# A change to a kernel

A Trainium2 kernel in Tile. Each change is traced through the code before it is run; then its result is given, and at the end why.

## The inputs

From the reference program:

~~~python
D_MODEL = 1024
BATCH = 1
SEQ = 512
DEPTH = 1
DN_HEADS = 4
DN_HEAD_DIM = 128
DN_WIDTH = DN_HEADS * DN_HEAD_DIM
CONV_WIDTH = 4
CHUNK = 64
SWA_HEADS = 8
SWA_KV_HEADS = 2
SWA_GROUP = SWA_HEADS // SWA_KV_HEADS
SWA_HEAD_DIM = 64
SWA_WIDTH = SWA_HEADS * SWA_HEAD_DIM
SWA_KV_WIDTH = SWA_KV_HEADS * SWA_HEAD_DIM
WINDOW = 128
MIX_WIDTH = DN_WIDTH + SWA_WIDTH
IN_SIZES = (3 * DN_WIDTH, DN_WIDTH, DN_HEADS, DN_HEADS, SWA_WIDTH, SWA_KV_WIDTH, SWA_KV_WIDTH)
IN_COLS = sum(IN_SIZES)
N_EXPERTS = 32
TOP_K = 4
D_FF = D_MODEL
SWIGLU_ALPHA = 1.702
SWIGLU_LIMIT = 7.0
MOE_BLOCK = 128
EPS = 1e-6
NEG = -1e30
kernel_name = 'hybrid_deltanet_swa_moe_adaln'
_drawn_inputs = setup_inputs
def setup_inputs(seed: int = 0) -> dict:
    key = jax.random.key(seed)
    ks = jax.random.split(key, 24)
    L = DEPTH
    def nrm(k, shape, scale):
        return jax.random.normal(k, shape, jnp.float32) * scale
    dt = jnp.exp(jax.random.uniform(ks[8], (L, DN_HEADS), jnp.float32,
                                    math.log(1e-3), math.log(1e-1)))
    return {
        'x': nrm(ks[0], (BATCH, SEQ, D_MODEL), 1.0),
        'c': nrm(ks[1], (BATCH, D_MODEL), 1.0),
        'w_ada': nrm(ks[2], (L, D_MODEL, 6 * D_MODEL), 0.5 * D_MODEL ** -0.5),
        'b_ada': nrm(ks[3], (L, 6 * D_MODEL), 0.02),
        'norm1_w': 1.0 + nrm(ks[4], (L, D_MODEL), 0.02),
        'w_in': nrm(ks[5], (L, D_MODEL, IN_COLS), D_MODEL ** -0.5),
        'conv_w': nrm(ks[6], (L, CONV_WIDTH, 3 * DN_WIDTH), CONV_WIDTH ** -0.5),
        'a_log': jnp.log(jax.random.uniform(ks[7], (L, DN_HEADS), jnp.float32, 1.0, 16.0)),
        'dt_bias': dt + jnp.log(-jnp.expm1(-dt)),
        'dn_norm_w': 1.0 + nrm(ks[9], (L, DN_HEAD_DIM), 0.02),
        'q_norm_w': 1.0 + nrm(ks[10], (L, SWA_HEAD_DIM), 0.02),
        'k_norm_w': 1.0 + nrm(ks[11], (L, SWA_HEAD_DIM), 0.02),
        'sinks': nrm(ks[12], (L, SWA_HEADS), 1.0),
        'w_out': nrm(ks[13], (L, MIX_WIDTH, D_MODEL), MIX_WIDTH ** -0.5),
        'norm2_w': 1.0 + nrm(ks[14], (L, D_MODEL), 0.02),
        'w_router': nrm(ks[15], (L, D_MODEL, N_EXPERTS), D_MODEL ** -0.5),
        'b_router': nrm(ks[16], (L, N_EXPERTS), 0.01),
        'w_up': nrm(ks[17], (L, N_EXPERTS, D_MODEL, 2 * D_FF), D_MODEL ** -0.5),
        'b_up': nrm(ks[18], (L, N_EXPERTS, 2 * D_FF), 0.01),
        'w_down': nrm(ks[19], (L, N_EXPERTS, D_FF, D_MODEL), D_FF ** -0.5),
        'b_down': nrm(ks[20], (L, N_EXPERTS, D_MODEL), 0.01),
    }
def setup_inputs(seed=0):
    import zlib
    import numpy as np
    out = dict(_drawn_inputs(seed))
    spreads = {}
    factors = {'norm1_w': 5.3,
     'dn_norm_w': 6.733,
     'q_norm_w': 8.0,
     'k_norm_w': 8.0,
     'sinks': 44.136,
     'norm2_w': 11.554,
     'b_router': 21.733,
     'b_up': 48.695,
     'b_down': 177.061}
    for name, (base, spread) in spreads.items():
        noise = np.random.default_rng([zlib.crc32(name.encode()), seed]).standard_normal(out[name].shape)
        drawn = base * np.exp(spread * noise) if base else spread * noise
        out[name] = jnp.asarray(drawn.astype(out[name].dtype))
    for name, factor in factors.items():
        out[name] = (out[name] * factor).astype(out[name].dtype)
    return out
~~~

## The kernel

This version passes the check below. Parts that the changes do not touch are left out, as marked.

~~~python
from collections import defaultdict
from contextlib import ExitStack, nullcontext
import numpy as np
import concourse.bass as bass
import concourse.tile as tile
from concourse import mybir
from concourse._compat import with_exitstack
F32 = mybir.dt.float32
F32R = mybir.dt.float32r
I32 = mybir.dt.int32
U32 = mybir.dt.uint32
AF = mybir.ActivationFunctionType
OP = mybir.AluOpType
AX = mybir.AxisListType
PSUM = bass.MemoryType.PSUM
DRAM = bass.MemoryType.DRAM
P = 128
D = 1024
T = 512
NT = T // P
KT = D // P
NE = 32
TOPK = 4
EPS = 1e-6
BIG = 1e33
RING = 3
RING2 = 9
RING3 = 3
RINGE = 1
OVQ = 17
THEN = 4
RINGS = {"w": RING2 - 1, "x": 1, "r": RING, "v": RING3 - 1, "vy": 1, "e": RINGE, "n": 1, "z": 1}
# ... lines 33 to 39 stand in the diff
CAP = 640
OVER = 128
SW = 256
NSTAT = 1
NB = [4] + [7, 5, 5, 4, 4, 4] + [3] * 9 + [2] * 14 + [1] * 2
NBMAX = max(NB)
SEQ = [4, 2, 3, 2, 4, 2, 2, 2, 3, 3, 3, 2, 4, 5, 2, 4, 3, 2, 2, 3, 2, 7, 2, 3, 3, 2, 5, 2, 2, 3, 1, 1]
ORDER = []
for _n in SEQ:
    ORDER.append(next(_r for _r in range(NE) if NB[_r] == _n and _r not in ORDER))
def _bonus(e):
    return np.where(e < NSTAT, 100000 * (NSTAT - e), 0)
LASTING = ("ID", "I64", "IOTA", "JADD64", "CAPR", "PIDX")
def _constants():
    p = np.arange(P)
    q = p % 64
    c64 = np.arange(64)
    same = (p[:, None] // 64) == (p[None, :] // 64)
    rel = p[:, None] + 128 - np.arange(256)[None, :]
    parts = [
        ("ID", p[:, None] == p[None, :]),
        ("USTR", same & (p[:, None] > p[None, :])),
        ("UINC", same & (p[:, None] <= p[None, :])),
        ("U64", q[:, None] <= c64[None, :]),
        ("ST64", q[:, None] < c64[None, :]),
        ("I64", q[:, None] == c64[None, :]),
        ("HPM", (p[:, None] // 64) == np.arange(2)[None, :]),
    ]
    for i in range(6):
        b = 1 << i
        m = ((q[:, None] // b) % 2 == 0) & ((c64[None, :] // b) == (q[:, None] // b + 1))
        parts.append((f"LV{i}", -m.astype(np.float32) if i == 0 else m))
    parts += [
        ("LT", p[:, None] < p[None, :]),
        ("IOTA", np.broadcast_to(np.arange(SW)[None, :], (P, SW))),
        ("TOKT", p[:, None] + P * np.arange(NT)[None, :] - T),
        ("JADD64", (p[:, None] // 64)),
        ("JROW32", 4 * (T + 64 * np.arange(2)[None, :] + p[:, None] % 32) + p[:, None] // 32),
        ("JROW64", 2 * (T + 64 * np.arange(2)[None, :] + p[:, None] % 64) + p[:, None] // 64),
        ("ROWT", T + p[:, None]),
        ("ISC", p[:, None] // 32 % 2 == np.arange(2)[None, :]),
        ("PIDX", p[:, None] % NE),
        ("KROW", np.broadcast_to((NE - 1 - np.arange(NE) + _bonus(np.arange(NE)))[None, :], (P, NE))),
        ("KCOL", (NE - 1 - p % NE + _bonus(p % NE))[:, None]),
        ("CAPR", np.broadcast_to((32 * np.asarray(NB))[None, :], (P, NE))),
        ("RELM", np.where((rel >= 0) & (rel < 128), rel, BIG)),
    ]
    off, cols, n = {}, [], 0
    parts.sort(key=lambda q: q[0] not in LASTING)
    for name, a in parts:
        a = np.asarray(a, np.float32)
        off[name] = (n, a.shape[1])
        n += a.shape[1]
        cols.append(a)
    return np.ascontiguousarray(np.concatenate(cols, axis=1)), off
CST, COFF = _constants()
NLAST = sum(COFF[_n][1] for _n in LASTING)
def _ap(t, offset, dims):
    return bass.AP(tensor=t.tensor, offset=t.offset + offset, ap=[list(d) for d in dims])
class Flow:
    LAT = {"P": 0.12, "V": 0.2, "S": 0.2, "G": 0.2, "D": 2.5, "N": 0.0}
    SWITCH = {"Pr": 0.37, "P": 0.1}
    def __init__(self, depth):
        self.depth, self.taken, self.back = depth, defaultdict(int), defaultdict(list)
        self.free, self.done, self.tasks, self.now, self.kind, self.hold = defaultdict(float), {}, [], 0.0, "Pr", False
    def mark(self, *key):
        self.done[key] = self.now
    def give(self, *tags):
        for t in tags:
            self.back[t].append(self.now)
    def add(self, prio, gen):
        t = [prio, len(self.tasks), self.now, None, gen]
        self.tasks.append(t)
        self.step(t)
    def step(self, t):
        t[3] = next(t[4], None)
        while t[3] is not None and not isinstance(t[3][0], str):
            if not all(k in self.done for k in t[3]):
                return
            t[2] = max([t[2]] + [self.done[k] for k in t[3]])
# ... lines 120 to 168 left out
def layer_kernel(ctx: ExitStack, tc: tile.TileContext, A, out, probe=None):
    nc = tc.nc
    V, S, G, TE = nc.vector, nc.scalar, nc.gpsimd, nc.tensor
# ... lines 172 to 176 left out
    const = ctx.enter_context(tc.tile_pool(name="const", bufs=1))
# ... lines 178 to 184 left out
    ce = early.enter_context(tc.tile_pool(name="ce", bufs=1, reuse_waits="tile"))
# ... lines 186 to 198 left out
    def pool_of(tag):
        return {"z": mz, "h": mh, "oS": mo, "kv": mo}.get(tag, mf if tag in ("x", "cv", "sv", "hh") else me)
    def big(tag, name, bufs):
        return pool_of(tag).tile([P, 2048], F32, name=name, tag=tag, bufs=bufs)
    def wk(tag, name, bufs, n=T):
        return pool_of(tag).tile([P, n], F32, name=name, tag=tag, bufs=bufs)
# ... lines 205 to 214 left out
    rows0 = wk("cv", "rows0", 4, P)[:8]
    rows = wk("cv", "rows", 4, P)[:24]
# ... lines 217 to 221 left out
    for i in range(NT):
        t = wk("x", "xt", 4, D)
        nc.sync.dma_start(t, x_rows[i * P:(i + 1) * P])
        xt.append(t)
    rows2 = wk("cv", "rows2", 4, P)[:51]
# ... lines 227 to 239 left out
    TAGS = {"cv": 4, "hu": 3, "act": 3, "aT": 4}
# ... lines 241 to 245 left out
    def rsqrt_exact(out_, in_, eps, scale, tmp):
        V.tensor_scalar(in_, in_, scale, eps, op0=OP.mult, op1=OP.add)
        S.activation(out_, in_, AF.Ln)
        S.activation(out_, out_, AF.Exp, scale=-0.5)
        V.tensor_tensor(tmp, out_, out_, op=OP.mult)
        V.scalar_tensor_tensor(tmp, tmp, -0.5, in_, op0=OP.mult, op1=OP.mult)
        V.scalar_tensor_tensor(out_, tmp, 1.5, out_, op0=OP.add, op1=OP.mult)
# ... lines 253 to 258 left out
    state = {}
    def behind(late, early):
        tc.add_manual_dep(late.ins, early.ins.name,
# ... lines 262 to 276 left out
        V.tensor_scalar(cact, cact, 1.0, None, op0=OP.add)
# ... lines 278 to 281 left out
    hT = [wk("h", "hT", 8) for _ in range(KT)]
# ... lines 283 to 288 left out
        for hf in range(2):
# ... lines 290 to 294 left out
        for hf in range(2):
# ... lines 296 to 315 left out
    wth += [wk("kv", "wth", 2, D)[:, :776] for _ in range(2)] + [wk("x", "wth", 4, D)[:, :776] for _ in range(2)]
# ... lines 317 to 333 left out
    def modulate(k):
        V.tensor_tensor(sc1[:, :, k], pm[:, 2 * k:2 * k + 2], cols[:, 16:32].rearrange("p (r k) -> p r k", r=2)[:, :, k], op=OP.add)
        V.scalar_tensor_tensor(a1[:, k:k + 1], sc1[:, 1, k:k + 1], 1.0, cols[:, 8 + k:9 + k], op0=OP.add, op1=OP.mult)
        hm[k] = wk("cv", "hm", 4)
# ... lines 338 to 342 left out
    def win_half(t, lo, hf, eng):
        hs = slice(D * hf, D * hf + D)
        h, l = split(t[:, hs], wk("x", "wih", 4, D), lo[:, hs], eng)
# ... lines 346 to 354 left out
    with tc.manual_schedule(engines={nc.vector.engine, nc.scalar.engine, nc.tensor.engine}):
        for k in range(KT + 1):
# ... lines 357 to 364 left out
            if k:
                hx.append(low(hm[k - 1], hi, wk("h", "hl", 8), V))
# ... lines 367 to 382 left out
    flow = Flow({"a": 2, "d": 3, "s": 2, "o": 1, "cv": 4, "sv": 2, "x": 4, "r": 3, "m": 7, "L0": 1, "L1": 1, "lp": 6, "room": 2, "kv": 2, "sm": 2,
                 "qS": 2, "on": 2})
    def tv(n):
        return 0.17 + 0.00105 * n
# ... lines 387 to 399 left out
    def gates():
        yield "V", 0.6, "cv"
        gt = wk("cv", "gt", 4)[0:8]
# ... lines 403 to 407 left out
        flow.give("cv")
# ... lines 409 to 421 left out
        V.scalar_tensor_tensor(xa, xa, 0.0, mn, op0=OP.max, op1=OP.add)
        V.scalar_tensor_tensor(gb[:, :, 0, :], xa, -1.0, bc(ea[:, None, :], [P, NT, 4]), op0=OP.mult, op1=OP.mult)
        V.tensor_scalar(be, be, 1.0, None, op0=OP.add)
# ... lines 425 to 453 left out
    def sigmoid(a, e):
# ... lines 455 to 460 left out
        yield "V", tv(T)
        V.scalar_tensor_tensor(e, a, 0.0, e, op0=OP.min, op1=OP.subtract)
        yield "S", ts(T)
        S.activation(e, e, AF.Exp)
    def win(c0):
# ... lines 466 to 469 left out
        for hf in range(2):
            hs = slice(D * hf, D * hf + D)
            yield "S", ts(D), "x"
            h = wk("x", "wih", 4, D)
            high(t[:, hs], h)
            eng = "VG"[hf]
            yield (eng, (tv if hf == 0 else tg_)(D)) + (("r",) if hf == 0 else ())
# ... lines 477 to 493 left out
    def conv_end(a, ct, dst, key):
        def tap(i):
            return cols[:, 32 + 12 * i + ct:33 + 12 * i + ct]
        yield "S", ts(T), "cv"
        y = wk("cv", "cv", 4)
        S.activation(y, a, AF.Copy, scale=tap(3))
        for s in (1, 2, 3):
            yield "V", tv(T)
            V.scalar_tensor_tensor(y[:, s:], a[:, :T - s], tap(3 - s), y[:, s:], op0=OP.mult, op1=OP.add)
        flow.give("a")
        yield "N", 0.0, "cv"
        e = wk("cv", "sg", 4)
        yield from sigmoid(y, e)
        yield CONV_END, (tg_ if CONV_END == "G" else tv)(T)
        (G if CONV_END == "G" else V).tensor_tensor(dst, y.rearrange("p (n c) -> p n c", c=64), e.rearrange("p (n c) -> p n c", c=64), op=OP.mult)
        flow.give("cv", "cv")
        flow.mark(*key)
    def conv(p, name, c0, prio):
        ct = c0 // P
        dst = None
        for j in range(2):
            a = yield from project(c0, j)
            if j == 0:
                if name == "q":
                    dst = qT[:, p]
                else:
                    yield "N", 0.0, "kv"
                    dst = kTv[name, p] = wk("kv", name + "T", 2, D).rearrange("p (n e c) -> p n e c", n=8, e=2)
            flow.add(prio, conv_end(a, ct + j, dst[:, :, j, :], ("head", name, p, j)))
        flow.give("x", "x", "r")
    def gate_end(a, h):
        yield "N", 0.0, "cv"
        e = wk("cv", "sg", 4)
        yield from sigmoid(a, e)
        yield "V", tv(T)
        V.scalar_tensor_tensor(state["zT"][:, h, :], a, cols[:, 80:81], e, op0=OP.mult, op1=OP.mult)
        flow.give("a", "cv")
        flow.mark("z", h)
    def gate(p, prio):
        yield [("values", 2, 1)]
        if p == 0:
            state["zT"] = big("z", "zT", 2).rearrange("p (h t) -> p h t", t=T)
# ... lines 536 to 543 left out
    def late_loads():
        spare = [t[:, D * q:D * q + D] for t in (oSt, state["LL"]) for q in range(2)]
# ... lines 546 to 552 left out
    def late(r):
# ... lines 554 to 569 left out
        yield ("V", tv(256)) + (() if r == 5 else ("sv",))
        m = g2s if r == 5 else wk("sv", "mod", 2)[:, 0:256]
# ... lines 572 to 580 left out
        flow.mark("late", r)
# ... lines 582 to 586 left out
    rt = ce.tile([P, NT, 10], F32, name="rt")
    qS, po = {}, {}
    def newton(out_, in_, eps, scale, tmp):
        yield "V", 0.15
        V.tensor_scalar(in_, in_, scale, eps, op0=OP.mult, op1=OP.add)
# ... lines 592 to 595 left out
        V.tensor_tensor(tmp, out_, out_, op=OP.mult)
        V.scalar_tensor_tensor(tmp, tmp, -0.5, in_, op0=OP.mult, op1=OP.mult)
        V.scalar_tensor_tensor(out_, tmp, 1.5, out_, op0=OP.add, op1=OP.mult)
    def swa_norms():
        for i in range(NT):
            for a, h0, h1 in ((0, 0, 8), (512, 8, 10)):
                n = 64 * (h1 - h0)
                yield "S", ts(n), "sv"
                sq = wk("sv", "swsq", 2)[:, :n]
                S.activation(sq, swt[i // 2][:, i % 2, a:a + n], AF.Square)
                yield "V", tv(n)
                V.tensor_reduce(ssq[:, i, h0:h1], sq.rearrange("p (h d) -> p h d", d=64), axis=AX.X, op=OP.add)
                flow.give("sv")
        yield from newton(rq[:, :, 0:8], ssq[:, :, 0:8], 64 * EPS, 1.0, rt[:, :, 0:8])
        yield from newton(rq[:, :, 8:10], ssq[:, :, 8:10], EPS, 1.0 / 64, rt[:, :, 8:10])
        flow.mark("norms")
    def swa_heads(i):
# ... lines 613 to 615 left out
        yield "V", tv(T), "sv", "sv"
        qn = wk("sv", "qn", 2)
        V.tensor_tensor(qn.rearrange("p (j kv d) -> p kv j d", kv=2, d=64), qk[:, 0:8].rearrange("p (kv j) d -> p kv j d", kv=2),
                        bc(rq[:, i, 0:8].rearrange("p (kv j) -> p kv j", kv=2)[:, :, :, None], [P, 2, 4, 64]), op=OP.mult)
        yield "V", tv(P)
        kn = wk("sv", "kn", 2)
# ... lines 622 to 631 left out
        yield "V", tv(T)
# ... lines 633 to 635 left out
        yield "V", tv(P)
# ... lines 637 to 639 left out
    def swa_weights(i, kv):
        yield [("heads", i), ("late", 5)]
# ... lines 642 to 644 left out
        L = state["LL"][:, 1024 * kv:1024 * kv + 1024].rearrange("p (h k) -> p h k", k=256)
        yield "N", 0.0, f"L{kv}", "sm"
        for jj in range(2):
# ... lines 648 to 652 left out
            for j in range(2):
                h = 2 * jj + j
                yield "V", tv(w)
# ... lines 656 to 658 left out
        state["qS", i] = state.get(("qS", i), 0) + 1
        if state["qS", i] == 2:
            flow.give("qS")
        mx, nm, den, es = (me.tile([P, 4], F32, name=f"sm{q}") for q in range(4))
        yield "V", tv(4 * w) + 0.3
# ... lines 664 to 674 left out
        V.tensor_tensor(den, den, es, op=OP.add)
# ... lines 676 to 682 left out
    def swa_values(i, kv):
        yield [("weights", i, kv)] + ([("values", i, 0)] if kv else [])
        L = state["LL"][:, 1024 * kv:1024 * kv + 1024].rearrange("p (h k) -> p h k", k=256)
        kts = range(0 if i else 1, 2)
        for kt in kts:
# ... lines 688 to 695 left out
            pT = wk("sv", "pT", 2)
# ... lines 697 to 704 left out
        if kv:
            yield "V", tv(T)
# ... lines 707 to 725 left out
    def lengths(p):
# ... lines 727 to 730 left out
        for z, name in enumerate("kq"):
            for j in range(2):
                yield [("head", name, p, j)]
                src = qT[:, p] if z else kTv["k", p]
                yield "S", ts(T), "cv"
                sq = wk("cv", "sq", 4)
# ... lines 737 to 743 left out
                flow.give("cv")
# ... lines 745 to 756 left out
        V.tensor_scalar(rqp, rqp, EPS, float(P), op0=OP.add, op1=OP.mult)
        flow.give("d")
        flow.mark("rq", p)
    def decay(p):
# ... lines 761 to 789 left out
        for z, name in enumerate("kq"):
# ... lines 791 to 799 left out
            if z:
                yield "V", tv(M)
                V.tensor_tensor(flat(aq[p]), pk, flat(aq[p]), op=OP.mult)
            else:
                yield "V", tv(M), "m"
# ... lines 805 to 810 left out
    def turned(p):
        yield [("rk", p)]
        if p == 0:
            state["vv"] = big("l", "vv", 3)
        rkd, nk = nrm[:, 3, p], nrm[:, 1, p]
        Vt[p] = state["vv"][:, 1024 * p:1024 * p + 1024].rearrange("p (n e) -> p n e", e=P)
# ... lines 817 to 821 left out
        for name in "kv":
            yield [("head", name, p, 0), ("head", name, p, 1)]
            src = kTv[name, p]
            for hf in range(2):
# ... lines 826 to 831 left out
                yield "V", tv(T)
                if name == "k":
                    V.tensor_tensor(Kg[p][:, ns], pv, col3(egc[:, p, ns], 4, P), op=OP.mult)
                    yield "V", tv(T)
# ... lines 836 to 844 left out
    def levels(p):
        for i in range(1, 6):
# ... lines 847 to 850 left out
            BT = state["BT", p, i] = mat("BT")
# ... lines 852 to 863 left out
    def again(p, i, X):
        state["XT"] = yield from flipped(X, "XT")
        flow.mark("XT", p, i)
    def inverse(p):
        yield [("A", p)]
        yield "V", tv(M), "m"
        XT = mat("XT")
        V.tensor_tensor(XT, Am[p], LV[0], op=OP.mult)
        yield "V", tv(M)
        V.tensor_tensor(XT, XT, I64, op=OP.add)
# ... lines 874 to 880 left out
        for i in range(1, 6):
# ... lines 882 to 884 left out
            BT = state["BT", p, i]
# ... lines 886 to 899 left out
            yield "V", tv(M), "m"
# ... lines 901 to 903 left out
            if i < 5:
                yield "V", tv(M), "m"
# ... lines 906 to 908 left out
                X = X2
            flow.give("m", "m")
            XT = XT2
        XTs[p] = XT
        flow.mark("X", p)
        see(f"aq{p}", flat(aq[p]))
        yield [("tm", "v", p), ("tm", "k", p)]
        na = nrm[:, 2, p]
        for hf in range(2):
            yield "P", 0.9, "d"
            pu = bank("d", "ps_u")
            for n in range(4):
                for hp in range(2):
                    o = slice(64 * hp, 64 * hp + 64)
                    TE.matmul(pu[o, P * n:P * n + P], lhsT=XT[o, 4 * hf + n, :], rhs=Vt[p][o, 4 * hf + n, :],
                              start=True, stop=True)
            ns = slice(4 * hf, 4 * hf + 4)
            yield "V", tv(T)
            V.scalar_tensor_tensor(Vt[p][:, ns], pu.rearrange("p (n e) -> p n e", e=P), -1.0, col3(na[:, ns], 4, P),
                                   op0=OP.mult, op1=OP.mult)
            flow.give("d")
        see(f"u{p}", Vt[p].rearrange("p n e -> p (n e)"))
        if p == 0:
            state["wT"] = big("l", "wT", 3).rearrange("p (h t) -> p h t", t=T)
        wT = state["wT"]
        for hp in range(2):
            yield "P", 1.9, "d"
            pw = bank("d", "ps_w")
            o = slice(64 * hp, 64 * hp + 64)
            for n in range(8):
                TE.matmul(pw[:, 64 * n:64 * n + 64], lhsT=Kg[p][o, n, :], rhs=XT[o, n, :], start=True, stop=True)
            yield "S", ts(T)
            S.copy(wT[:, 2 * p + hp, :], pw)
            flow.give("d")
        flow.give("m")
        flow.mark("in", p)
    bcv, wo, y1 = {}, [], [[None, None] for _ in range(NT)]
    g2p = const.tile([P, 512], F32, name="g2p")
    h2d = dram.tile([ROWS, D], F32, name="h2d")
    ted = dram.tile([2 * NE * CAP, 1], F32, name="ted")
    sums = const.tile([P, 2, NT, NE], F32, name="sums")
    gsa, ohs = sums[:, 0], sums[:, 1]
    oha = kS.rearrange("p (i k e) -> p i k e", k=TOPK, e=NE)
    slots = const.tile([P, NT, 3, TOPK], F32, name="slots")
    ten = const.tile([P, SW], F32, name="ten")
    def modulation(*names):
        gm = big("hh", "gm", 2)
        for q, n in enumerate(names):
            r = ("g1", "s2", "a2", "g2").index(n)
            yield [("late", r + 2)]
            bcv[n] = gm[:, D * q:D * q + D]
            yield "D&", 1.5
            nc.sync.dma_start(bcv[n], bc(modd[r:r + 1], [P, D]))
            flow.mark(n)
    def loads():
        yield [("win", 1792, 1)]
        for jj in range(2):
            yield "D&", 2.9, "r"
            t = slot("wos").rearrange("p (j n) -> p j n", n=D)
            for kv in range(2):
                nc.sync.dma_start(t[64 * kv:64 * kv + 64],
                                  w_out[0, 512 + 256 * kv + 128 * jj:512 + 256 * kv + 128 * jj + 128].rearrange("(j d) n -> d j n", d=64))
            wo.extend([t[:, 0], t[:, 1]])
        flow.mark("wos")
        yield [("zmm", 0), ("zmm", 1)]
        for i in range(NT):
            for hf in range(2):
                y1[i][hf] = wk("h", "y1", 8)
                yield "D&", 0.75
                nc.sync.dma_start(y1[i][hf], x_rows[P * i:P * i + P, 512 * hf:512 * hf + 512])
            flow.mark("y1", i)
            if i == 0:
                yield from modulation("g1", "s2")
        yield "D&", 2.9, "r"
        wd_ = w_out[0, 0:512].rearrange("(j d) n -> j d n", d=P)
        t = slot("wod").rearrange("p (j n) -> p j n", n=D)
        nc.sync.dma_start(t, wd_[0:2].rearrange("j d n -> d j n"))
        wo.extend([t[:, 0], t[:, 1]])
        for j in (2, 3):
            yield "D&", 1.5, "kv"
# ... lines 989 to 995 stand in the diff
        zero = wk("x", "zero", 4, D)
        V.memset(zero, 0.0)
        nc.sync.dma_start(h2d[T:ROWS], zero[:ROWS - T])
        nc.sync.dma_start(out[T:ROWS], zero[:ROWS - T])
        flow.give("x")
        yield "D&", 0.5, "x"
        fix = wk("x", "fix", 4, D)
# ... lines 1003 to 1008 stand in the diff
        for q in range(3):
            nc.sync.dma_start(bdx[NE * q:NE * q + NE], A["b_down"][0])
        state["bdr"] = bdr = bdh.bitcast(F32R)
        yield "V", tv(D)
        V.tensor_tensor(bdx, bdx, bcv["g2"][:3 * NE], op=OP.mult)
        yield "S", ts(D)
        S.copy(bdr, bdx)
        yield "G", tg_(D)
# ... lines 1017 to 1028 stand in the diff
            a = None
            for j in range(4):
                yield ("P", 0.86) + (("a",) if j == 0 else ())
                if a is None:
                    a = bank("a", "ps_y")
                TE.matmul(a, lhsT=oS[:, j, P * i:P * i + P], rhs=wo[j][:, 512 * hf:512 * hf + 512], start=(j == 0), stop=(j == 3))
            yield "V", tv(T), "cv"
            tmp = wk("cv", "yt", 4)
            V.tensor_tensor(tmp, a, bcv["g1"][:, 512 * hf:512 * hf + 512], op=OP.mult)
            flow.give("a")
            yield "G", tg_(T)
            yv = y1[i][hf]
            G.tensor_tensor(yv, yv, tmp, op=OP.add)
            flow.give("cv")
        flow.mark("yS", i)
    def out_delta(i):
        yield [("wod",), ("yS", i), ("oT", 2 * i + 1)]
        for hf in range(2):
            a = None
            for j in range(4):
                yield ("P", 0.86) + (("a",) if j == 0 else ())
                if a is None:
                    a = bank("a", "ps_y")
                TE.matmul(a, lhsT=state["oT"][:, j, P * i:P * i + P], rhs=wo[4 + j][:, 512 * hf:512 * hf + 512],
# ... lines 1053 to 1062 stand in the diff
    def table(i, s0, pay, sels):
        pay = pay.rearrange("p (k c e) -> p k c e", k=TOPK, c=2)
        yield "V", 0.7
        V.tensor_tensor(pay[:, :, 0], oha[:, i], bc(slots[:, i, 2, :, None], k3), op=OP.mult)
        V.tensor_tensor(pay[:, :, 1], oha[:, i], bc(slots[:, i, 1, :, None], k3), op=OP.mult)
        sel = []
        for k2 in range(2):
            yield "V", 0.8
            sel.append(sels[k2]().rearrange("p (k s) -> p k s", k=2))
            for k in (2 * k2, 2 * k2 + 1):
                if s0:
                    V.tensor_scalar(sel[k2][:, k % 2], C("IOTA"), float(s0), slots[:, i, 0, k:k + 1], op0=OP.add, op1=OP.is_equal)
                else:
                    V.tensor_scalar(sel[k2][:, k % 2], C("IOTA"), slots[:, i, 0, k:k + 1], None, op0=OP.is_equal)
        def sum_(psum):
            for k in range(TOPK):
                TE.matmul(psum[64 * (k % 2):64 * (k % 2) + 64], lhsT=pay[:, k].rearrange("p c e -> p (c e)"), rhs=sel[k // 2][:, k % 2],
                          start=(k < 2), stop=(k >= 2))
        return pay, sum_
    def router_bias():
        yield [("wr",), ("s2",)]
        s2c = ce.tile([P, KT], F32, name="s2c")
        state["sb"] = sb = ce.tile([P, NE], F32, name="sb")
        yield "P", 0.9, "s"
        pb = bank("s", "ps_sb")
        for k in range(KT):
            TE.matmul(pb[:, k:k + 1], lhsT=bcv["s2"][:, P * k:P * k + P], rhs=ident[:, 0:1], start=True, stop=True)
        yield "V", 0.15
        V.tensor_copy(s2c, pb[:, 0:KT])
        flow.give("s")
        yield "P", 0.9, "s"
        pb = bank("s", "ps_sb")
        for k in range(KT):
            TE.matmul(pb[:, 0:NE], lhsT=bc(s2c[:, k:k + 1], [P, P]), rhs=state["wr"][:, k, :], start=(k == 0), stop=(k == KT - 1))
        yield "V", 0.15
        V.tensor_tensor(sb, pb[:, 0:NE], small[:, 16:48], op=OP.add)
        flow.give("s")
        flow.mark("bias")
    def second_norm(i, ssb, h2):
        for hf in range(2):
            yield [("y", i, hf)]
            yield "S", ts(T) + 0.2, "s"
            S.activation(bank("s", "junk"), y1[i][hf], AF.Square, accum_out=ssb[:, hf:hf + 1])
            flow.give("s")
        yield "V", 0.12
        V.tensor_tensor(ssb[:, 0:1], ssb[:, 0:1], ssb[:, 1:2], op=OP.add)
        yield from newton(ssb[:, 2:3], ssb[:, 0:1], EPS, 1.0 / D, ssb[:, 3:4])
        flow.mark("rstd", i)
        yield [("h2T", i)]
        for hf in range(2):
            hs = slice(512 * hf, 512 * hf + 512)
            yield "V", tv(T)
            V.scalar_tensor_tensor(h2[:, hs], h2[:, hs], ssb[:, 2:3], bcv["s2"][:, hs], op0=OP.mult, op1=OP.add)
        yield "S", 0.1
        S.dma_start(h2d[P * i:P * i + P], h2)
        flow.give("x")
        see(f"h2_{i}", h2)
        flow.mark("h2", i)
    spare = []
    def rooms():
        yield [("oT", 7)]
        if "room" not in state:
            state["room"] = True
            t = big("z", "room", 2)
            spare.extend([[t[:, 512 * q:512 * q + 512] for q in (0, 1)], [t[:, 512 * q:512 * q + 512] for q in (2, 3)]])
        yield "N", 0.0, "room"
        return spare.pop(0)
    def leave(room):
        spare.append(room)
        flow.give("room")
    def route(i):
        xm = y1[i]
        yield [("y", i, 0), ("wr",), ("a2",)] + [("route", i - 2)] * (i > 1)
        yield "N", 0.0, "cv"
        rt = wk("cv", "rt", 4)
        pay, t3, lTs = rt[:, 0:256], rt[:, 0:P].rearrange("p (k e) -> p k e", e=NE), rt[:, P:2 * P]
        cuts = {"at": 256}
        for n, w in (("lo", NE), ("v8", 8), ("g4", 8), ("ss", 4), ("i4", 4)):
            a = cuts["at"]
            cuts[n], cuts["at"] = rt[:, a:a + w], a + w
        lo, v8, g4, ssb, i4 = (cuts[n] for n in ("lo", "v8", "g4", "ss", "i4"))
        oh = oha[:, i]
        yield "N", 0.0, "x"
        h2 = wk("x", "h2", 4, D)
        flow.add(PR["rt"] - 0.2 * i if i < NT - 1 else PR["norm"], second_norm(i, ssb, h2))
        room = yield from rooms()
        h2T = []
        for hf in range(2):
            hs = slice(512 * hf, 512 * hf + 512)
            yield [("y", i, hf)]
            yield "V", tv(T)
            V.tensor_tensor(h2[:, hs], xm[hf], bcv["a2"][:, hs], op=OP.mult)
            yield "P", 0.55, "s"
            pt = bank("s", "ps_h2T")
            for k in range(4):
                TE.transpose(pt[:, P * k:P * k + P], h2[:, 512 * hf + P * k:512 * hf + P * k + P], ident)
            yield "S", ts(T)
            t = room[hf]
            S.copy(t, pt)
            flow.give("s")
            h2T.append(t)
        flow.mark("h2T", i)
        wr = state["wr"]
        tag = "od"[i % 2]
        yield "P", 1.0, tag
        pr = bank(tag, "ps_rt")
        lgT, pos, pte = pr[:, 2 * NE:2 * NE + P], pr[:, NE:2 * NE], pr[:, SW:2 * SW]
        lg = pr[:, 0:NE]
        for z in range(2):
            for q in range(4):
                k = 2 * q + z
                TE.matmul(lgT[NE * q:NE * q + NE], lhsT=wr[:, k, :], rhs=h2T[k // 4][:, P * (k % 4):P * (k % 4) + P],
                          start=(z == 0), stop=(z == 1))
        leave(room)
        yield "V", 0.25
        V.tensor_copy(lTs, lgT)
        yield "P", 0.2
        for q in range(2):
            TE.matmul(lg, lhsT=lTs, rhs=C("I64", NE * q, NE * q + NE), start=(q == 0), stop=(q == 1))
        ix = ce.tile([P, 8], U32, name="ix", bufs=2)
        si4 = ce.tile([P, TOPK], I32, name="si4", bufs=2)
        yield [("rstd", i), ("bias",)]
        yield "V", 1.0
        V.scalar_tensor_tensor(lo, lg, ssb[:, 2:3], state["sb"], op0=OP.mult, op1=OP.add)
        V.max(v8, lo)
        V.max_index(ix, v8, lo)
        V.tensor_copy(i4, ix[:, 0:4])
        V.tensor_tensor(oh, bc(C("IOTA")[:, None, 0:NE], k3), bc(i4[:, :, None], k3), op=OP.is_equal)
        V.tensor_reduce(ohs[:, i], oh.rearrange("p k e -> p e k"), axis=AX.X, op=OP.add)
        V.tensor_scalar(g4[:, 4:5], v8[:, 0:1], -1.0, None, op0=OP.mult)
        flow.mark("chosen", i)
        yield "P", 0.2
        for q in range(i):
            TE.matmul(pos, lhsT=bc(one, [P, P]), rhs=ohs[:, q], start=(q == 0), stop=False)
        TE.matmul(pos, lhsT=C("LT"), rhs=ohs[:, i], start=(i == 0), stop=True)
        S.activation(g4[:, 0:4], v8[:, 0:4], AF.Exp, bias=g4[:, 4:5], accum_out=g4[:, 5:6])
        yield "V", 1.0
        V.reciprocal(g4[:, 5:6], g4[:, 5:6])
        V.tensor_scalar(slots[:, i, 1], g4[:, 0:4], g4[:, 5:6], None, op0=OP.mult)
        V.tensor_tensor(t3, oh, bc(pos[:, None, :], k3), op=OP.mult)
        V.tensor_reduce(slots[:, i, 0], t3, axis=AX.X, op=OP.add)
        V.tensor_copy(si4, slots[:, i, 0])
        V.tensor_scalar(si4, si4, P - 1, None, op0=OP.bitwise_and)
        V.tensor_scalar(slots[:, i, 2], si4, -1.0, C("TOKT", i, i + 1), op0=OP.mult, op1=OP.add)
        flow.add(PR["ten"][i], tabled(i, pay, pte, tag))
    def tabled(i, pay, pte, tag):
        room = yield from rooms()
        pay, sum_ = yield from table(i, 0, pay, [lambda: room[0], lambda: room[1]])
        yield "P", 1.5
        sum_(pte)
# ... lines 1213 to 1219 stand in the diff
        flow.mark("ten", i)
        yield [("h2", i)]
        flow.give(tag, "cv")
        flow.mark("route", i)
    stores = []
    def finish(i):
        yield [("route", i), ("bd",), ("g2",)]
        xm = y1[i]
        see(f"gs{i}", gsa[:, i])
        yield "V", 0.4, "sv"
        fin = wk("sv", "fin", 2)
        gs = fin[:, 0:3 * NE].rearrange("p (c e) -> p c e", e=NE)
        V.tensor_copy(gs[:, 0:3:2].bitcast(F32R), bc(gsa[:, i, None], [P, 2, NE]))
        V.tensor_tensor(gs[:, 1].bitcast(F32R), gsa[:, i], gs[:, 0], op=OP.subtract)
        gT = fin[:3 * NE, P:2 * P].bitcast(F32R)
        yield "P", 0.12, "s"
        pg = bank("s", "ps_gT")
        TE.transpose(pg[:3 * NE, 0:P], fin[:, 0:3 * NE], ident)
        yield "S", 0.3
        S.copy(gT, pg[:3 * NE, 0:P])
        flow.give("s")
        for hf in range(2):
            yield "Pr", 0.44, "s"
            pb = bank("s", "ps_bd")
            TE.matmul(pb, lhsT=gT, rhs=state["bdr"][:, 512 * hf:512 * hf + 512], start=True, stop=True)
            yield "V", tv(T)
            yv = xm[hf]
            V.tensor_tensor(yv, yv, pb, op=OP.add)
            flow.give("s")
            if i < NT - 1:
                yield "S", 0.35
            stores.append(S.dma_start(out[P * i:P * i + P, 512 * hf:512 * hf + 512], yv))
        flow.give("sv")
    def recur():
        yield [("in", 0), ("in", 1)] + [("late", r) for r in range(2, 6)] + [("values", 3, 1)]
        once.close()
        state["ml2"] = ml2 = early.enter_context(tc.tile_pool(name="ml2", bufs=2, reuse_waits="tile"))
        state["oT"] = big("z", "oT", 2).rearrange("p (h t) -> p h t", t=T)
        Sst = None
        for n in range(8):
            vn = ml2.tile([P, 2, P], F32, name="vn", bufs=3)
            ch = slice(64 * n, 64 * n + 64)
            if n:
                yield "P", 0.65, "d"
                pw = bank("d", "ps_ws")
                for p in range(2):
                    for hp in range(2):
                        TE.matmul(pw[64 * hp:64 * hp + 64, P * p:P * p + P], lhsT=state["wT"][:, 2 * p + hp, ch],
                                  rhs=Sst[:, 2 * p + hp, :], start=True, stop=True)
                for p in range(2):
                    yield "V", tv(P)
                    V.scalar_tensor_tensor(vn[:, p], pw[:, P * p:P * p + P], nrm[:, 2, p, n:n + 1], Vt[p][:, n],
                                           op0=OP.mult, op1=OP.add)
                flow.give("d")
            else:
                yield "V", 0.4
                for p in range(2):
                    V.tensor_copy(vn[:, p], Vt[p][:, n])
            flow.add(PR["oout"], output(n, vn, Sst))
            if n < 7:
                Snew = ml2.tile([P, 4, P], F32, name="Sst")
                yield "P", 0.65, "d", "d"
                pS = [bank("d", "ps_s") for _ in range(2)]
                for p in range(2):
                    for hp in range(2):
                        o = slice(64 * hp, 64 * hp + 64)
                        TE.matmul(pS[hp][:, P * p:P * p + P], lhsT=Kd[p][o, n, :], rhs=vn[o, p, :], start=True, stop=True)
                for p in range(2):
                    for hp in range(2):
                        h = 2 * p + hp
                        yield "V", tv(P)
                        if n:
                            V.scalar_tensor_tensor(Snew[:, h, :], Sst[:, h, :], dec[:, hp, p, n:n + 1],
                                                   pS[hp][:, P * p:P * p + P], op0=OP.mult, op1=OP.add)
                        else:
                            V.tensor_copy(Snew[:, h, :], pS[hp][:, P * p:P * p + P])
                flow.give("d", "d")
                Sst = Snew
                yield [("ob", n)]
    def output(n, vn, Sst):
        ml2 = state["ml2"]
# ... lines 1301 to 1317 left out
        if n:
            for p in range(2):
                yield "V", tv(P)
# ... lines 1321 to 1334 left out
        for p in range(2):
            yield "V", tv(P)
# ... lines 1337 to 1343 left out
        yield "V", tv(256)
        V.tensor_tensor(state["oT"][:, :, ch], pt[:, 0:256].rearrange("p (h c) -> p h c", c=64), state["zT"][:, :, ch], op=OP.mult)
# ... lines 1346 to 1390 left out
    def places():
        yield [("perm",)] + [("ten", i) for i in range(NT)]
        yield "P", 1.0, "d"
        pgi = bank("d", "ps_gi")
        for g in range(ngr):
            TE.matmul(pgi[:, NE * g:NE * g + NE], lhsT=ten[:, P * g:P * g + P], rhs=permc[:, 0:NE], start=True, stop=True)
# ... lines 1397 to 1405 left out
    state["LL"] = big("l1", "LL", 1)
    with tc.manual_schedule(engines={nc.vector.engine, nc.scalar.engine, nc.tensor.engine, nc.gpsimd.engine, nc.sync.engine}):
# ... lines 1408 to 1415 left out
        def swa():
            flow.add(PR["swa"], swa_norms())
            for i in range(NT):
                flow.add(PR["swa"], swa_heads(i))
                for kv in range(2):
                    flow.add(PR["swa"], swa_weights(i, kv))
                    flow.add(PR["swa"] - 1, swa_values(i, kv))
# ... lines 1423 to 1426 left out
        for hf in range(2):
# ... lines 1428 to 1431 left out
        flow.add(PR["conv"], chain(*(conv(p, n, c0, PR["cend"]) for n, p, c0 in order)))
        for p in range(2):
            for f in (lengths, decay, turned, inverse, levels):
                flow.add(PR["in"] + (f is levels), f(p))
        flow.add(PR["swa"], swa())
        flow.add(1, late_loads())
        flow.add(PR["late"], chain(*(late(r) for r in range(2, 6))))
        flow.add(PR["z"], chain(*(gate(p, PR["z"]) for p in range(2))))
        flow.add(PR["load"], loads())
        flow.add(PR["rec"], recur())
        for i in range(NT):
            flow.add(PR["yS"], out_swa(i))
            flow.add(PR["yT"], out_delta(i))
            flow.add(PR["rt"] - 0.2 * i if i < NT - 1 else PR["last"], route(i))
            if i < NT - 1:
                flow.add(PR["fin"], finish(i))
        flow.add(PR["rt"], router_bias())
        flow.add(PR["rank"], ranks())
# ... lines 1450 to 1452 left out
    def targets():
        for w, n in pieces:
            pv = pT_.tile([P, 512], F32, name="ps_sl", tag="t")[:, :2 * n * NE].rearrange("p (b c e) -> p b c e", c=2, e=NE)
            for b in range(n):
                for j in range(P // w):
                    TE.matmul(pv[w * j:w * j + w, b].rearrange("p c e -> p (c e)"), lhsT=ten[:, 64 * b:64 * b + w], rhs=permc,
# ... lines 1459 to 1510 left out
    see("oT", state["oT"].rearrange("p h t -> p (h t)"))
# ... lines 1512 to 1516 left out
    def room_for(name, bufs=1):
        return ctx.enter_context(tc.tile_pool(name=name, bufs=bufs, side="right", reuse_waits="tile"))
# ... lines 1519 to 1540 left out
    def turn(xs):
        xT = []
        for xg, rows_ in xs:
            xt_ = moe.tile([P, KT, P], F32, name="xTe", bufs=3)
            for hf in range(2):
# ... lines 1546 to 1548 left out
                state["turned", hf] = (S.copy if hf else V.tensor_copy)(xt_[:, 4 * hf:4 * hf + 4, :rows_], pt[:, :, :rows_])
# ... lines 1550 to 1569 left out
    def held(u, last, ks):
        return tc.If(last[1] > u[0]) if last is not None and u == last[0] and len(ks) > 1 else nullcontext()
    def up_pass(us, wu, xT, at, last=None):
        pu = {u: [pU.tile([P, 512], F32, name="ps_up", tag="u") for _ in range(u[1] // 32)] for u in us}
        for z, ks in enumerate(STEPS):
            for f in at.pop(ks[0], ()):
                f()
            for u in turns(us, z):
                s0, w = u
                m = 8 * w
                with held(u, last, ks):
# ... lines 1581 to 1594 left out
        V.tensor_scalar(g, g, 7.0, None, op0=OP.min)
# ... lines 1596 to 1598 left out
        V.tensor_tensor(g, g, sgm, op=OP.mult)
        V.scalar_tensor_tensor(l, l, 1.0, g, op0=OP.add, op1=OP.mult)
# ... lines 1601 to 1610 left out
    def down(us, wd, aT, last=None):
        py = {u: pU.tile([P, 512], F32, name="ps_dn", tag="u") for u in us}
        for z, kts in enumerate(STEPS):
            for u in turns(us, z):
                w = u[1]
                m, nf = 8 * w, w // 16
                with held(u, last, kts):
# ... lines 1618 to 1622 left out
    def put(u, py, sidx, gate):
        m = 8 * u[1]
        yv = moel.tile([P, 512], F32, name="yv", bufs=3)[:, 0:m]
        V.scalar_tensor_tensor(yv, py[:, 0:m], gate, gate2[u[1]], op0=OP.mult, op1=OP.mult)
        G.indirect_dma_start(out=outv[u[1]], out_offset=bass.IndirectOffsetOnAxis(ap=sidx, axis=0),
                             in_=yv, in_offset=None, compute_op=OP.add, bounds_check=T * D // m - 1, oob_is_err=False)
# ... lines 1629 to 1631 left out
    def overflow_list():
# ... lines 1633 to 1651 left out
        for q, t in enumerate((ten, te2)):
# ... lines 1653 to 1665 left out
        tv = ta[:NE].rearrange("p (q e) -> p q e", e=NE)
        ov, nov, cumi, oh_, cm, tri, er = (tv[:, q] for q in range(8, 15))
# ... lines 1668 to 1682 left out
        V.tensor_tensor(oh_, oh_, cumi, op=OP.mult)
# ... lines 1684 to 1687 left out
        V.tensor_tensor(nov, oh_, er, op=OP.mult)
# ... lines 1689 to 1699 left out
    def fetch_up(q):
        r = ORDER[q]
        e = nc.sync.value_load(eri[0:1, r:r + 1], min_val=0, max_val=NE - 1)
        state["e%d" % q] = e
        ws = weights_of(e)
        wu = load_up(ws[0], (lambda: load_bias(ORDER[0], NB[ORDER[0]], bias)) if q == 1 else None, THEN)
        if q > 1:
            load_bias(e, NB[r], bias)
            down_of[q - 1] = load_down(state["dn"])
        state["dn"] = ws[1]
# ... lines 1710 to 1714 left out
    with tc.manual_schedule(engines={nc.sync.engine, nc.tensor.engine, nc.vector.engine, nc.scalar.engine}):
# ... lines 1716 to 1720 left out
        for d in stores[-2:]:
            behind(d, state["turned", 1])
        bbs = {0: spread_bias(NB[ORDER[0]], bias)}
        load_bias(state["e1"], NB[ORDER[1]], bias)
        acts, pend, last = {}, [], {}
        for q in range(NE + 1):
            if q < NE:
                r = ORDER[q]
                last[q] = None
                if len(units(NB[r])) > 1:
                    last[q] = units(NB[r])[-1], TE.value_load(cnti[0:1, r:r + 1], min_val=0, max_val=T)
# ... lines 1732 to 1742 left out
                elif q + 1 == NE:
                    down_of[q] = load_down(state["dn"])
                for z, us in enumerate(passes(NB[r])):
                    pu = up_pass(us, ups[q], xT[q], {3: [turn_acts], 5: [turn_next] if z == 0 else []}, last[q])
# ... lines 1747 to 1753 left out
            if q:
                r = ORDER[q - 1]
                us = units(NB[r])
                py = down(us, down_of.pop(q - 1), acts.pop(q - 1), last.pop(q - 1))
# ... lines 1758 to 1785 left out
        py = down(us, wd, {u: turn_act(u, swiglu(u, pu[u], bo)) for u in us})
# ... lines 1787 to 1803 left out
~~~

## The check

Each version is built for the chip and then run in the instruction-level simulator with its race detector on. The run must end, and the outputs must be finite and agree with the reference within bounds. A version can fail by a data race, a semaphore race, a deadlock, NaN or inf, wrong values, a read of memory that it has not written, or a refusal by the build. The simulator fills memory that was never written with NaN and refuses most reads of bytes that still belong to an earlier tile. Tile gives a tile its slot at its first write; tiles of one tag take their slots in the order in which the code first writes them, while other ready work may be reordered; a deadlock over slots is found when the kernel is built. The race detector takes semaphore waits and drains, with what follows from them, as order. Queue order serves between TensorE's matmuls and transposes, except in the row-tile case below; on another engine it does not order a compute instruction's write after an earlier compute instruction's read, whatever the distance. It also counts as data races, when nothing orders them, two engines on one PSUM bank and 32-partition quadrant, reads included; two matmuls from different row tiles of one tiling mode into one bank and quadrant; and two Pool instructions in which different Q7 cores both read or both write the same 16 partitions, the cores being counted from each operand's start partition. A wait on an engine's compute instruction covers its earlier compute instructions. Most reads of SBUF or PSUM bytes last written under another tensor's name are refused, padding included.

## Change 1, to the kernel above

~~~diff
--- before.py
+++ after.py
@@ -33,7 +33,7 @@
 SLACK = 0.0
 LATES = {0: 3, 3: 6, 6: 8}
 CONV_END = "V"
-PR = {"ten": (5, 5, 5, 1.5), "last": 0.5, "rank": 0.3, "norm": 1.5, "swa": 1, "conv": 5, "cend": 4, "in": 4, "late": 1, "z": 2, "load": 1, "yS": 4.5, "fin": 5, "rt": 4, "yT": 3, "rec": 1, "oout": 2}
+PR = {"ten": (2.5, 2.5, 2.5, 1.5), "last": 0.5, "bd": 6, "rank": 0.3, "norm": 1.5, "swa": 1, "conv": 5, "cend": 4, "in": 4, "late": 1, "z": 2, "load": 1, "yS": 4.5, "fin": 6, "rt": 4, "yT": 3, "rec": 1, "oout": 3.5}
 UBANKS = 6
 SLOT = 2048
 ROWS = 640
@@ -989,7 +989,7 @@
             t = wk("kv", "wod", 2, D)
             nc.sync.dma_start(t, wd_[j])
             wo.append(t)
-        flow.add(PR["yT"], gated())
+        flow.mark("wod")
         yield from modulation("a2", "g2")
         nc.sync.dma_start(g2p, _ap(modd, 3 * D, [[512, 2], [0, 64], [1, 512]]))
         yield "N", 0.0, "x"
@@ -1003,6 +1003,8 @@
         state["wr"] = wr = fix[:, 0:256].rearrange("p (k e) -> p k e", e=NE)
         nc.sync.dma_start(wr, A["w_router"][0].rearrange("(k p) e -> p k e", p=P))
         flow.mark("wr")
+        flow.add(PR["bd"], biases())
+    def biases():
         yield [("g2",)]
         yield "D", 2.0, "x", "x"
         bdx, bdh = (wk("x", n, 4, D)[:3 * NE] for n in ("bdx", "bdh"))
@@ -1017,12 +1019,6 @@
         G.tensor_tensor(bdr[2 * NE:], bdx[2 * NE:], bdh[2 * NE:], op=OP.subtract)
         flow.give("x")
         flow.mark("bd")
-    def gated():
-        yield [("g1",)]
-        for j in range(4):
-            yield "V", tv(D)
-            V.tensor_tensor(wo[4 + j], wo[4 + j], bcv["g1"], op=OP.mult)
-        flow.mark("wod")
     def out_swa(i):
         yield [("wos",), ("y1", i), ("values", i, 1), ("g1",)]
         for hf in range(2):
@@ -1053,10 +1049,13 @@
                           start=(j == 0), stop=(j == 3))
             flow.add(PR["rt"] - 1 if i < NT - 1 else PR["last"], out_end(i, hf, a))
     def out_end(i, hf, a):
-        yield "V", tv(T)
+        yield "V", 2 * tv(T), "cv"
+        tmp = wk("cv", "yt", 4)
+        V.tensor_tensor(tmp, a, bcv["g1"][:, 512 * hf:512 * hf + 512], op=OP.mult)
+        flow.give("a")
         yv = y1[i][hf]
-        V.tensor_tensor(yv, yv, a, op=OP.add)
-        flow.give("a")
+        V.tensor_tensor(yv, yv, tmp, op=OP.add)
+        flow.give("cv")
         flow.mark("y", i, hf)
         flow.hold = i == NT - 1
     k3 = [P, TOPK, NE]
@@ -1213,7 +1212,8 @@
         leave(room)
         yield "V", 0.5
         V.tensor_reduce(gsa[:, i], pay[:, :, 1].rearrange("p k e -> p e k"), axis=AX.X, op=OP.add)
-        if i == 0:
+        if "ten" not in state:
+            state["ten"] = True
             V.tensor_copy(ten, pte)
         else:
             V.tensor_tensor(ten, ten, pte, op=OP.add)
~~~

### Trace

1. The hunks, in the diff's order.
- `PR`: `"ten"` goes from 5 to 2.5 for tiles 0 to 2, `"fin"` to 6, `"oout"` to 3.5; `"bd": 6` is new. This alters the order in which `flow` emits instructions.
- `loads`: `flow.add(PR["yT"], gated())` becomes `flow.mark("wod")`.
- The tail of `loads` from `yield [("g2",)]` becomes the task `biases()`; tag `x`, tiles `bdx`, `bdh`.
- `gated()` is removed: four `V.tensor_tensor` on `wo[4 + j]`.
- `out_end`: new tile `tmp`, tag `cv`, [128, 512] fp32; reads PSUM bank `a`, `bcv["g1"]`, `y1[i][hf]`.
- `tabled`: the copy into `ten` is chosen by a flag in `state`, not by `i == 0`.

2. Arithmetic of the `g1` move. Before: `wo[4 + j][d, n] *= g1[n]`, with `bcv["g1"]` broadcast over partitions by `bc(modd[r:r + 1], [P, D])`; then `y += a`. After: `tmp = a * g1[:, 512*hf:512*hf+512]`, `y += tmp`. For hf = 0 the columns are 0..511, for hf = 1 they are 512..1023, the same as the slice of `wo[4 + j]` in `out_delta`. The factor depends only on the output column, so it leaves the sum over j and d. Same value up to fp32 rounding.

3. Operands. The first op has one PSUM input (`a`), one SBUF input and an fp32 SBUF output. The Trainium skill, page "PSUM — Partial Sum Buffer", allows VectorE at most one tensor input from PSUM; this has one. The second op has two SBUF inputs, both starting at partition 0. The tile name `"yt"` in tag `cv` has the shape of `wk("cv", "yt", 4)` in `out_swa`, so the tag's four slots do not grow. `tmp` is written whole by the first op before the second reads it.

4. Is `bcv["g1"]` defined when `out_end` reads it? `flow.mark("wod")` in `loads` comes after the loop that runs `modulation("g1", "s2")` at i = 0. Also `out_delta` waits on `("yS", i)`, which `out_swa` marks after waiting on `("g1",)`. The DMA write is traced before the read, and Tile orders the pair.

5. Lifetime of `gm`. Tag `hh` has 2 slots; the printed lines take it twice, for ("g1", "s2") and ("a2", "g2"). `s2` lives in the same tile as `g1` and is read in `second_norm(3)`, which waits on `("y", 3, hf)`, marked at the end of `out_end(3, hf)`. So the last read of `g1` precedes the tile's existing last read, and no slot is held longer. Other users of `hh` would be in left-out lines.

6. Removed block, its waits. `gated` waited on `("g1",)` (covered in step 4) and stood between the `wod` DMAs and the matmuls. Now the matmuls read `wo[4 + j]` straight from the DMA'd tiles; `wo` has 4 + 2 + 2 = 8 entries before the mark. `gated` also ordered TensorE behind VectorE work; that edge protected only `wo`. Dependencies on tiles are generated by Tile from the accesses.

7. Can the new `cv` request close a cycle in `flow`? Depth `"cv": 4`, `"a": 2`. `out_end` now holds `a` and asks for `cv`. Holders of `cv` late in the kernel: `route(i)` takes one and returns it in `tabled` by `flow.give(tag, "cv")`. `route(i)` starts after `("y", i, 0)` and `("route", i - 2)`, so at most two routes hold `cv`. `route(i)` then waits on `("y", i, 1)`, which needs `out_end(i, 1)`, which needs a `cv`. Count at i = 1: route(0), route(1) hold 2; 2 remain. At i = 3: route(2), route(3) hold 2, route(1) has returned its slot; 2 remain. `out_swa` and `out_end` take `cv` and give it back without any wait on `a` in between. Any use by `ranks` is in left-out lines; `finish` uses `sv`. No cycle from the printed lines.

8. Real slots against `flow`'s count. Each `wk("cv", ...)` is preceded by a request and followed by `give`. `rt` is first written later than it is requested (in `second_norm`, through `ssb`), while `tmp` is written at once. Slots go out at first write, so real occupancy never exceeds the counted 4. All readers of `tmp` are traced before `flow.give("cv")`.

9. Bank `a`. `flow.give("a")` follows the only read of `a`. A later `bank("a", ...)` is a new tile, whose first matmul waits for the release of the old one. Both halves of `out_delta(i)` use the two `a` slots in turn.

10. `biases()`. Is a local of `loads` lost by the split? The body uses `wk`, `A`, `bcv["g2"]`, `state`, and defines `bdx`, `bdh`, `bdr` itself. `biases` is defined at kernel level before the flow runs, `PR["bd"]` exists. It is added at the same point where the code ran inline, so only its priority changes, 1 to 6. Tag `x`, depth 4: `fix` holds one, `biases` asks for two, each route holds `h2`. If it runs late, two routes plus `fix` hold 3 and one slot is free; the routes do not wait on `("bd",)`, only `finish` does. After one `flow.give("x")`, `bdh` stays: `fix` + `bdh` + two `h2` = 4, which fits. If `biases` takes its two first, its steps wait on nothing held by a route. Whether `flow` takes two slots at once is in lines 120 to 168, left out; a partial hold of one slot still lets the routes finish, since two routes and `fix` leave exactly that one.

11. `finish(3)` is not added to the flow and runs in left-out lines; it reads `state["bdr"]`, set once `biases` has run inside the flow.

12. The `ten` flag. Is `"ten"` already a key of `state`? Printed string keys are `zT`, `LL`, `vv`, `XT`, `wT`, `bdr`, `wr`, `sb`, `room`, `ml2`, `oT`, `dn`, `e1`...; `flow.mark("ten", i)` writes `flow.done`, not `state`. `ten` is a local from `const.tile`, so nothing suggests an earlier key. The first `tabled` traced copies, the other three add. If tile 1 is traced before tile 0, the copy is still first. Test, set and copy have no `yield` between them. All four are VectorE accesses of one tile, ordered by Tile. Each slot gets its value from one token, so the sum is independent of order.

13. Priorities elsewhere. `pos` in `route(i)` reads `ohs[:, q]` for q < i. It waits on `("route", i - 2)` but not on `("chosen", i - 1)`: could route(i) trace that read before route(i-1) writes `ohs[:, i-1]`? Route(i) needs `oT` of chunk 2i+1, two recurrence steps after route(i-1)'s, plus `out_delta`, `out_end`, the norm and a room. The changed `"oout"` could bunch the `output` tasks, yet `recur` yields on `("ob", n)` every step, which keeps chunks spaced. Both routes wait on `("a2",)`, `("wr",)` and `("bias",)`; the priority of `route` is unchanged, 4 − 0.2·i, and how `flow` breaks such ties is left out. This stays possible but is not shown by printed lines. `pte` and `pos` share bank `pr`, held until `tabled` ends, and Tile serialises engines within one tile's bank.

14. Weighing. Values are unchanged, operands are legal, slots suffice. Remaining risk: the emission order of `ohs` (step 13) and slot ordering under the manual schedule, both resting on left-out scheduler lines. The riskiest new access is `tmp` from tag `cv` while bank `a` is held; it is closed by `[("route", i - 2)] * (i > 1)`, which leaves two slots free. The forecast is a pass.

Verdict before the run: it passes the check (chance of passing: 77 in 100).

### Result

The version passed the check. It also gave the right result on a Trainium2 chip.

## Why change 1 passed

A near version read memory that it had not written, or went out of bounds:

~~~text
RuntimeError: Attempt to read data for sbuf tensor ten_735 (id: 100) accessed memory that's uninitialized
~~~

From that version to this one:

~~~diff
--- before.py
+++ after.py
@@ -1213,5 +1213,6 @@
         yield "V", 0.5
         V.tensor_reduce(gsa[:, i], pay[:, :, 1].rearrange("p k e -> p e k"), axis=AX.X, op=OP.add)
-        if i == 0:
+        if "ten" not in state:
+            state["ten"] = True
             V.tensor_copy(ten, pte)
         else:
~~~

The weak place is the first access of `ten`. It comes from `const.tile` and no printed line clears it, so the first `tabled` task traced must copy and the later ones add. The rule comes from the code: Tile follows the order in which `flow` traces the accesses.

The wait `[("route", i - 2)] * (i > 1)` is empty for tiles 0 and 1. `route(2)` starts after `tabled(0)` ends and `route(3)` after `tabled(1)` ends, so the first is tile 0 or tile 1, and no printed wait decides which.

The near version kept `if i == 0:` and was stopped reading `ten_735` uninitialized. The message names no instruction. The reader is likely `V.tensor_tensor(ten, ten, pte, op=OP.add)` in `tabled(1)`, traced before the copy in `tabled(0)`. That copy would also have overwritten tile 1's entries (not run).

`if i == 0:` also stood in the kernel before the change. No printed wait protected it there; its priorities evidently traced tile 0 first. Which altered priority or task turned the order is decided in left-out `Flow` lines.

`if "ten" not in state:` with `state["ten"] = True` gives the copy to whichever task arrives first, with no `yield` between test and copy. Each entry comes from one token, so the sum does not depend on order.

The trace in hindsight. Step 12 decided it: "If tile 1 is traced before tile 0, the copy is still first." Step 14 misplaced the risk, calling `tmp` "the riskiest new access"; the near version's failure puts it at the first access of `ten`.

Step 13 is false for one tile: "the priority of `route` is unchanged, 4 − 0.2·i" holds for tiles 0 to 2; tile 3 takes `PR["last"]`, 0.5. Its spacing argument fails too: `rooms` yields `[("oT", 7)]`, so every route is held at its room until the last chunk, and the spacing of the chunks does not order the routes after that.

Step 8 is false where it says that each `wk("cv", ...)` is preceded by a request: `rows0`, `rows`, `rows2` and `hm` take tag `cv` with no printed request, before `flow` is made.

Steps 5, 7, 10, 11 and 13 rested on left-out lines. The result settles them for this schedule: no deadlock over `hh`, `cv` or `x` slots, and no read of `ohs` before its write. No printed wait closes the `ohs` order of step 13.

To carry over. When a change alters the priorities of a scheduler that decides trace order, find each accumulator initialised by an index test such as `if i == 0:` and check that a wait forces that index first. Where no wait does, add one, clear the accumulator before the tasks, or give the initialising write to whichever task is traced first.
